# A change to a kernel

A Trainium2 kernel in raw Bass. Each change is traced through the code before it is run; then its result is given, and at the end why.

## The inputs

From the reference program:

~~~python
D_MODEL = 1024
BATCH = 1
SEQ = 512
DEPTH = 1
HEAD_DIM = 64
FOX_HEADS = 8
FOX_W = FOX_HEADS * HEAD_DIM
CONV_WIDTH = 512
CONV_K = 3
NSA_HEADS = 8
NSA_KV_GROUPS = 2
NSA_W = NSA_HEADS * HEAD_DIM
NSA_KV_W = NSA_KV_GROUPS * HEAD_DIM
CMP_LEN = 32
CMP_STRIDE = 16
SEL_LEN = 64
SEL_TOP = 16
WIN = 512
Q_BLOCK = 128
D_FF = 2816
FFN_CONV_K = 3
N_BRANCH = 3
EPS = 1e-6
NEG_INF = -1e30
FORCE_BONUS = 1e4
IN_SIZES = (D_MODEL, D_MODEL, D_MODEL,
            FOX_W, FOX_W, FOX_W, FOX_HEADS,
            CONV_WIDTH, CONV_WIDTH, CONV_WIDTH,
            NSA_W,
            NSA_KV_W, NSA_KV_W,
            NSA_KV_W, NSA_KV_W,
            NSA_KV_W, NSA_KV_W,
            NSA_HEADS * 3)
IN_DIM = sum(IN_SIZES)
FOX_F_OFFSET = 3 * D_MODEL + 3 * FOX_W
kernel_name = 'hybrid_fox_shortconv_nsa_block'
~~~

The reference program's inputs, by name, type and shape:

~~~text
x: float32 [1, 512, 1024]
norm_mix_g: float32 [1, 1024]
w_in: float32 [1, 1024, 7456]
b_in: float32 [1, 7456]
cmp_pe_k: float32 [1, 32, 64]
cmp_w1_k: float32 [1, 2048, 64]
cmp_w2_k: float32 [1, 64, 64]
cmp_pe_v: float32 [1, 32, 64]
cmp_w1_v: float32 [1, 2048, 64]
cmp_w2_v: float32 [1, 64, 64]
sc_conv_w: float32 [1, 3, 512]
w_br_a: float32 [1, 512, 1024]
w_br_b: float32 [1, 512, 1024]
w_br_c: float32 [1, 512, 1024]
w_o: float32 [1, 1024, 1024]
norm_ffn_g: float32 [1, 1024]
w_up: float32 [1, 1024, 5632]
ffn_conv_w: float32 [1, 3, 2816]
w_down: float32 [1, 2816, 1024]
norm_final_g: float32 [1024]
~~~

## The kernel

This version passes the check below. Parts that the changes do not touch are left out, as marked.

~~~python
import concourse.bass as bass
from concourse import mybir
from contextlib import ExitStack
D_MODEL = 1024
SEQ = 512
HEAD_DIM = 64
FOX_HEADS = 8
NSA_HEADS = 8
BR_W = 512
D_FF = 2816
CMP_LEN = 32
CMP_STRIDE = 16
EPS = 1e-6
NEG = -8e30
SCALE = HEAD_DIM ** -0.5
P128 = 128
KT = D_MODEL // P128
QT = SEQ // P128
FT = D_FF // P128
PAIRS = FOX_HEADS // 2
CH = KT * P128
O_GA, O_GB, O_GC = 0, D_MODEL, 2 * D_MODEL
O_FQ = 3 * D_MODEL
O_FK = O_FQ + BR_W
O_FV = O_FK + BR_W
O_FF = O_FV + BR_W
O_CB = O_FF + FOX_HEADS
O_CC = O_CB + BR_W
O_CX = O_CC + BR_W
O_NQ = O_CX + BR_W
O_KC = O_NQ + BR_W
O_VC, O_KS, O_VS, O_KW, O_VW = (O_KC + P128 * n for n in range(1, 6))
O_NG = O_VW + P128
C_GATE = 0
C_FQ, C_FK = 24, 28
C_CB, C_CC, C_CX = 32, 36, 40
# ... lines 37 to 66 left out
N_BLK = SEQ // CMP_STRIDE
CZ_W = 2 * N_BLK + 2
HALF_R = CMP_STRIDE // 2
P_LEN = [P128 * (i + 1) for i in range(QT)]
P_OFF = [0, 128, 384, 768]
P_ALL = sum(P_LEN)
T_LEN = [SEQ - P128 * j for j in range(QT)]
T_OFF = [0, 512, 1024, 896]
def hybrid_block(nc, x, norm_mix_g, w_in, b_in, cmp_pe_k, cmp_w1_k, cmp_w2_k, cmp_pe_v, cmp_w1_v,
                 cmp_w2_v, sc_conv_w, w_br_a, w_br_b, w_br_c, w_o, norm_ffn_g, w_up, ffn_conv_w,
                 w_down, norm_final_g, out):
    F = mybir.dt.float32
    R = mybir.dt.float32r
# ... lines 80 to 86 left out
    with ExitStack() as ctx:
        def sb(name, shape, dt=F, scope=ctx):
            return scope.enter_context(nc.sbuf_tensor(name, shape, dt))
        def sem(name):
            return ctx.enter_context(nc.semaphore(name))
# ... lines 92 to 119 left out
        br_hi = sb("br_hi", [P128, 2 * PAIRS, SEQ], R)
        br_lo = sb("br_lo", [P128, 2 * PAIRS, SEQ], R)
# ... lines 122 to 126 left out
        vn = sb("vn", [P128, 2, 2, QT, P128], R, att)
# ... lines 128 to 135 left out
        pt_lo = sb("pt_lo", [P128, 2, P_ALL], R, att)
        pt_hi = sb("pt_hi", [P128, 2, P_ALL], R, att)
# ... lines 138 to 153 left out
        vc = sb("vc", [P128, 2, P128], R, att)
        cz = sb("cz", [P128, 2, HALF_R, CZ_W], F, att)
        hid_s = sb("hid_s", [HEAD_DIM, 2, CZ_W], F, att)
        hid_t = sb("hid_t", [HEAD_DIM, 2, 2 * N_BLK], F, att)
        hid_b = sb("hid_b", [HEAD_DIM, 2], F, att)
        hid_k = sb("hid_k", [HEAD_DIM, 2 * N_BLK], F, att)
        alibi = sb("alibi", [P128, 2, SEQ], F, att)
        pad_att = sb("pad_att", [P128, 16], F, att)
        with ExitStack() as s:
# ... lines 163 to 176 left out
            w1 = sb("w1", [P128, 2, HALF_R, 2, HEAD_DIM], F, s)
            w2k = sb("w2k", [HEAD_DIM, 2, P128], F, s)
            w2v = sb("w2v", [HEAD_DIM, HEAD_DIM], F, s)
            hid_v = sb("hid_v", [HEAD_DIM, 2, 2, 2 * N_BLK], F, s)
        with ExitStack() as s:
            g_c = sb("g_c", [P128, KT, SEQ], F, s)
            mix = sb("mix", [P128, KT, SEQ], F, s)
            c_hi = sb("c_hi", [P128, PAIRS, SEQ], R, s)
            c_lo = sb("c_lo", [P128, PAIRS, SEQ], R, s)
            g_a = sb("g_a", [P128, SEQ], F, s)
            g_b = sb("g_b", [P128, SEQ], F, s)
            o_s = sb("o_s", [P128, SEQ], F, s)
            o_t = sb("o_t", [P128, SEQ], F, s)
# ... lines 190 to 207 left out
        S = [ctx.enter_context(nc.psum_tensor(f"s_bank{n}", [P128, SEQ], F)) for n in range(5)]
        O = ctx.enter_context(nc.psum_tensor("o_bank", [P128, SEQ], F))
        Z = [ctx.enter_context(nc.psum_tensor(f"z_bank{n}", [P128, SEQ], F)) for n in range(2)]
        banks = [*S, O, *Z]
# ... lines 212 to 238 left out
        v2_ready = sem("v2_ready"); v2_hi = sem("v2_hi"); v2_lo = sem("v2_lo")
# ... lines 240 to 249 left out
        pt_ready = sem("pt_ready")
        pt_hi_done = sem("pt_hi_done")
        pt_lo_done = sem("pt_lo_done")
        pv_s_done = sem("pv_s_done")
        pv_done = sem("pv_done")
        o_hi_done = sem("o_hi_done"); o_lo_done = sem("o_lo_done")
        o_saved = sem("o_saved"); o_sum = sem("o_sum"); o_mid = sem("o_mid")
        cz_ready = sem("cz_ready"); hid_done = sem("hid_done"); hid_ready = sem("hid_ready"); hid_sum = sem("hid_sum")
        gelu_done = sem("gelu_done")
        cmp_done = sem("cmp_done"); cmp_hi = sem("cmp_hi"); cmp_lo = sem("cmp_lo")
# ... lines 260 to 278 left out
        x_bank = [S[4], O, Z[0], S[3], S[0], S[1], S[2], Z[1]]
        v2_bank = x_bank[0:QT]
        def pt_part(tile, b):
            if b < 4:
                return tile[:, b // 2, SEQ * (b % 2):SEQ * (b % 2) + SEQ], S[b][:, :]
            return tile[:, :, 2 * SEQ:P_ALL], S[4][:, :].rearrange("p (a q) -> p a q", a=2)
# ... lines 285 to 288 left out
        def load_v2_part(queue, n, logits):
            k0, k1 = V2_K[n]
            to = raw[:, n % 2, 0:V2_W * (k1 - k0)].rearrange("p (k m) -> p k m", m=V2_W)
            if logits:
                cols, done = ((V2_V, O_FF, FOX_HEADS), (V2_V + FOX_HEADS, O_NG, 3 * NSA_HEADS)), lg_loaded[n]
            else:
                cols, done = ((0, O_VS, P128), (P128, O_VW, P128)), raw_loaded[n % 2]
            for c, o, m in cols:
                queue.dma_start(to[:, :, c:c + m], w_k[:, k0:k1, o:o + m]).then_inc(done, 16)
        @block.sync
        def _(sp):
# ... lines 300 to 309 left out
            def load_nq(n, slot, t):
                raw_free(n)
                for g in range(2):
                    sp.dma_start(view(slot, KT)[:, :, 64 * g:64 * g + 64],
                                 w_k[:, :, ds(O_NQ + 256 * g + HEAD_DIM * t, HEAD_DIM)]).then_inc(raw_loaded[slot], 16)
# ... lines 315 to 321 left out
            rows = [(0, 32, b_in[O_GA:O_FV]), (C_CB, 12, b_in[O_CB:O_NQ]),
# ... lines 323 to 330 left out
            for c, n, src in rows:
                sp.dma_start(rows1[c:c + n, :], src.rearrange("(r m) -> r m", m=P128)).then_inc(rows_loaded, 16)
            for g in range(2):
                sp.dma_start(rows1[C_NQ:C_NQ + PAIRS, 64 * g:64 * g + 64],
                             b_in[O_NQ + 256 * g:O_NQ + 256 * g + 256].rearrange("(r m) -> r m", m=HEAD_DIM)) \
                    .then_inc(rows_loaded, 16)
            sp.dma_start(rows1[C_PEK:C_PEK + CMP_LEN, 0:HEAD_DIM], cmp_pe_k[0]).then_inc(rows_loaded, 16)
            sp.dma_start(rows2[C_PEV:C_PEV + CMP_LEN, 0:HEAD_DIM], cmp_pe_v[0]).then_inc(rows_loaded, 16)
# ... lines 339 to 365 left out
            def fox_loads(i, last):
                n = N_FOX + 6 * i
                def load_w1(b):
                    for s in range(2):
                        for h in range(2):
                            sp.dma_start(w1[64 * s:64 * s + 64, b, ds(2 * i, 2), h, :],
                                         (cmp_w1_k, cmp_w1_v)[b][0].rearrange("(h s r d) m -> h s d r m", h=2, s=2, d=HEAD_DIM)
# ... lines 373 to 382 left out
                if last:
# ... lines 384 to 401 left out
            def load_yc(n, m):
                raw_free(n)
                for g in range(2):
                    sp.dma_start(view(n % 2, 4)[64 * g:64 * g + 64, :, :],
                                 w_br[2].rearrange("(g t d) n -> g d t n", g=2, d=HEAD_DIM)[g, :, :, P128 * m:P128 * (m + 2)]) \
# ... lines 407 to 462 left out
            for t in range(QT):
                for h, done in enumerate((y_low, y_high)):
                    sp.wait_ge(done, t + 1)
                    cols = slice(BR_W * h, BR_W * h + BR_W)
                    sp.dma_start(out_v[:, t, cols], y_out[:, t, cols]).then_inc(y_stored, 16)
            sp.wait_ge(y_stored, 32 * QT)
        @block.gpsimd
        def _(pool):
            def split_lo(slot, n, wide=CH):
                pool.wait_ge(hi_split, n + 1)
                pool.tensor_tensor(w_lo[:, slot, 0:wide], raw[:, slot, 0:wide], w_hi[:, slot, 0:wide].bitcast(F), ALU.subtract) \
                    .then_inc(lo_split, 1)
            pool.memset(rows1[:, HEAD_DIM:P128], 0.0).then_inc(rows_zero, 1)
            pool.memset(rows2[:, HEAD_DIM:P128], 0.0).then_inc(rows_zero, 1)
# ... lines 477 to 509 left out
            with pool.Fori(0, PAIRS) as i:
                n = N_FOX + 6 * i
                split_lo(0, n + 1)
                split_lo(1, n + 2)
                pool.wait_ge(masked, i + 1)
                pool.wait_ge(fbias_loaded, 16 * i + 16)
                for a in range(2):
                    pool.tensor_tensor(f_diag[:, a, :, :], f_bias[:, a, :].rearrange("p (t m) -> p t m", m=P128),
                                       tri[:, :].rearrange("p (o m) -> p o m", o=1).to_broadcast([P128, QT, P128]), ALU.add) \
                        .then_inc(diag_ready, 1)
                split_lo(0, n + 3)
                pool.wait_ge(vf_lo, QT)
# ... lines 522 to 528 stand in the diff
                split_lo(0, n + 5)
                split_lo(1, n + 6)
            assert N_NSA % 2 == 1 and N_END % 2 == 0
            for n in range(N_CMP + 1, N_NSA + 2):
                split_lo(n % 2, n)
            for a in range(2):
                pool.iota(alibi[:, a, :], [[1, SEQ]], base=P128 - SEQ, channel_multiplier=-1,
                          allow_small_or_imprecise_dtypes=True).then_inc(alibi_ready, 1)
            pool.wait_ge(alibi_ready, 2)
            pool.affine_select(out=alibi[:, :, :], in_=alibi[:, :, :], compare_op=ALU.is_ge, fill=64 * NEG,
                               base=SEQ - P128, pattern=[[0, 2], [-1, SEQ]], channel_multiplier=1).then_inc(alibi_ready, 1)
# ... lines 540 to 544 left out
            for m in range(KT):
                split_lo((N_WO + m + 2) % 2, N_WO + m + 2)
                if m:
                    pool.wait_ge(sq_done, m + 1)
                    pool.wait_ge(acc_done, m - 1)
                    pool.tensor_tensor(x_acc[:, :], x_acc[:, :], x_sq[:, m % 2, :], ALU.add).then_inc(acc_done, 1)
# ... lines 551 to 554 left out
            pool.tensor_tensor(last_lo[:, :], last_raw[:, :], last_hi[:, :].bitcast(F), ALU.subtract).then_inc(last_lo_done, 1)
            split_lo(1, N_END - 1)
        @block.tensor
        def _(pe):
            def mm3(out, w, r, first, last, onto=False):
                pe.matmul(out, w[0], r[0], start=first, stop=False, skip_group_check=onto)
                pe.matmul(out, w[0], r[1], start=False, stop=False, skip_group_check=onto)
                return pe.matmul(out, w[1], r[0], start=False, stop=last, skip_group_check=onto)
# ... lines 563 to 566 left out
            def project(slot, z, n, z_count, act=(h_hi, h_lo), ready=None):
                pe.wait_ge(z_free[z], z_count)
                pe.wait_ge(lo_split, n + 1)
                for k in range(KT):
                    if ready:
                        pe.wait_ge(ready, k + 1)
                    mm = mm3(Z[z][:, :], wt(slot, k), (act[0][:, k, :], act[1][:, k, :]), k == 0, k == KT - 1)
                mm.then_inc(tile_done, 1)
            def branch(slot, z, n, z_count, br, k0):
                pe.wait_ge(z_free[z], z_count)
                pe.wait_ge(lo_split, n + 1)
                for k in range(PAIRS):
                    mm = mm3(Z[z][:, :], wt(slot, k0 + k), (br_hi[:, br + k, :], br_lo[:, br + k, :]), k == 0, k == PAIRS - 1)
                mm.then_inc(tile_done, 1)
            def scores(kh, kl, pair, saved=None):
                def qk(tiles):
                    for part in range(3):
                        for a, i, place in tiles:
                            rows, toks = slice(64 * a, 64 * a + 64), slice(P128 * i, P128 * i + P128)
                            bank, col = place
                            mm = pe.matmul(banks[bank][:, col:col + P_LEN[i]], (q_hi, q_hi, q_lo)[part][rows, toks],
                                           (kh, kl, kh)[part][rows, 0:P_LEN[i]], start=(part == 0), stop=(part == 2))
                            if part == 2 and i != 2:
                                mm.then_inc(scored, 1)
# ... lines 591 to 599 left out
                else:
# ... lines 601 to 606 left out
                    pe.wait_ge(scored, 6 * pair + 3)
                    qk((t0[1], t1[0]))
            def transposes(pair):
                def pt(a, j, bank, col):
                    for i in range(j, QT):
                        mm = pe.transpose(S[bank][:, col + P128 * (i - j):col + P128 * (i - j + 1)],
                                          p_f[:, a, P_OFF[i] + P128 * j:P_OFF[i] + P128 * (j + 1)], ident[:, :])
                    return mm
                for a in range(2):
                    pe.wait_ge(normed, 2 * pair + a + 1)
                    pt(a, 0, 2 * a, 0).then_inc(pt_ready, 1)
                    pt(a, 1, 2 * a + 1, 0)
                    pt(a, 3, 2 * a + 1, T_LEN[1]).then_inc(pt_ready, 1)
# ... lines 620 to 632 stand in the diff
            def x_tile(k, t):
                return pe.transpose(x_bank[k][:, P128 * t:P128 * t + P128], x_n[:, t, P128 * k:P128 * k + P128], ident[:, :])
            pe.wait_ge(consts, 3)
            for t in range(QT - 1):
                pe.wait_ge(x_normed, t + 1)
                for k in range(KT - 1):
                    x_tile(k, t)
            pe.wait_ge(rows_loaded, 16 * 12)
            pe.transpose(Z[1][:, 0:N_COLS1], rows1[:, :], ident[0:N_COLS1, 0:N_COLS1])
            pe.transpose(Z[1][:, P128:P128 + N_COLS2], rows2[:, :], ident[0:N_COLS2, 0:N_COLS2]).then_inc(cols_t, 1)
            for k in range(KT - 1):
# ... lines 644 to 647 left out
            for t in range(QT):
                mm = x_tile(KT - 1, t)
            mm.then_inc(x_t, 1)
            for n, (k0, k1) in enumerate(V2_K):
                pe.wait_ge(lo_split, n + 1)
                for k in range(k0, k1):
# ... lines 654 to 657 left out
                    for t in range(QT):
                        if k == 0:
                            pe.wait_ge(h_lo_done, t + 1)
                        toks = slice(P128 * t, P128 * t + P128)
                        mm = mm3(v2_bank[t][:, 0:V2_W], (h_hi[:, k, toks], h_lo[:, k, toks]), w, k == 0, k == KT - 1)
                mm.then_inc(tile_done, 1)
            for n in range(N_V2, N_FOX):
                pe.wait_ge(lo_split, n + 1)
                for kk in range(2):
                    k = 2 * (n - N_V2) + kk
                    w = [p[:, n % 2, BR_W * kk:BR_W * kk + BR_W] for p in (w_hi, w_lo)]
                    for t in range(QT):
                        if k == 0 and t == QT - 1:
                            pe.wait_ge(v2_ready, 1)
                        toks = slice(P128 * t, P128 * t + P128)
                        mm = mm3(S[t][:, :], (h_hi[:, k, toks], h_lo[:, k, toks]), w, k == 0, k == KT - 1)
                mm.then_inc(tile_done, 1)
                if n == N_V2:
                    pe.wait_ge(lg_ready, QT)
                    for t in range(QT):
                        mm = pe.transpose(Z[1][0:32, P128 * t:P128 * t + P128], lg_t[:, t, :], ident[:, :])
                    mm.then_inc(fg_t, 1)
            project(1, 0, N_FOX, Z_FOX[0])
            with pe.Fori(0, PAIRS) as i:
# ... lines 682 to 687 left out
                pe.wait_ge(pt_lo_done, 5 * i + 1)
                pe.wait_ge(o_lo_done, i + 1)
# ... lines 690 to 700 left out
            for b in range(2):
                pe.wait_ge(cz_ready, 6 * b + 6)
                for r in range(HALF_R):
                    mm = pe.matmul(S[1 + b][:, 0:CZ_W], w1[:, b, r, :, :].rearrange("p h m -> p (h m)"), cz[:, b, r, :],
                                   start=(r == 0), stop=(r == HALF_R - 1))
                mm.then_inc(hid_done, 1)
            project(N_NSA % 2, 0, N_NSA, Z_NSA[0])
            pe.wait_ge(gelu_done, 1)
            for g in range(2):
                mm = pe.matmul(S[4][:, N_BLK * g:N_BLK * g + N_BLK], w2k[:, g, :], hid_k[:, N_BLK * g:N_BLK * g + N_BLK],
                               start=True, stop=True)
            mm.then_inc(cmp_done, 1)
            pe.wait_ge(gelu_done, 5)
            for g in range(2):
                mm = pe.matmul(O[:, 64 * g:64 * g + 64], hid_v[:, g, :, :].rearrange("p d c -> p (d c)"), w2v[:, :], start=True, stop=True)
            mm.then_inc(cmp_done, 1)
            def nsa_pair(i, first):
                n, z = N_NSA + 8 * i, 5 * i
                z0, z1 = Z_NSA[0] + z, Z_NSA[1] + z
                if not first:
# ... lines 721 to 723 left out
                pe.wait_ge(pt_lo_done, 5 * (PAIRS + 2 * i) + 1)
                pe.wait_ge(o_lo_done, PAIRS + i + 1)
                pe.wait_ge(cmp_lo, 3)
                scores(nk_hi[:, 2, :], nk_lo[:, 2, :], PAIRS + 2 * i)
                for t in range(QT):
                    toks = slice(P128 * t, P128 * t + P128)
                    to = (S[0], O)[t // 2][:, P_LEN[1] + P128 * (t % 2):P_LEN[1] + P128 * (t % 2) + P128]
                    pe.matmul(to, q_hi[:, toks], kc[:, :, :].rearrange("p s c -> p (s c)"), start=True, stop=False)
                    mm = pe.matmul(to[:, 0:2 * N_BLK], q_lo[:, toks], kc_hi, start=False, stop=True)
                mm.then_inc(c_scored, 1)
# ... lines 734 to 739 left out
                for t in range(QT):
                    mm = pe.transpose(O[:, P128 * t:P128 * t + P128], c_d[:, t, :, :].rearrange("p d c -> p (d c)"), ident[:, :])
                mm.then_inc(c_t, 1)
                project(1, 1, n + 4, z1 + 2)
                pe.wait_ge(c_t_lo, i + 1)
                for a, to in enumerate((O, S[0])):
                    pe.matmul(to[:, :], vc[:, a, :], c_pt[:, :], start=True, stop=False)
                product(vn[:, 0, :, :, :], PAIRS + 2 * i, (False, False), (False, True)).then_inc(pv_s_done, 1)
# ... lines 748 to 753 left out
                product(vn[:, 1, :, :, :], PAIRS + 2 * i + 1, (False, True), (True, True)).then_inc(pv_done, 1)
# ... lines 755 to 758 left out
            for kind, m in MIX_ORDER:
# ... lines 760 to 762 left out
                else:
                    pe.wait_ge(lo_split, n + 1)
                    for mt in range(2):
                        pe.wait_ge(z_free[tau % 2], Z_MIX[tau % 2] + tau // 2)
                        for k in range(PAIRS):
                            pe.wait_ge(o_lo_done, PAIRS + k + 1 + 1)
                            mm = mm3(Z[tau % 2][:, :], wt(n % 2, k, 4, P128 * mt), (c_hi[:, k, :], c_lo[:, k, :]),
                                     k == 0, k == PAIRS - 1)
                        mm.then_inc(tile_done, 1)
                        tau += 1
                n += 1
            for m in range(KT):
                project((N_WO + m) % 2, m % 2, N_WO + m, Z_WO[m % 2] + m // 2, (br_hi, br_lo),
# ... lines 776 to 778 left out
            pe.matmul(S[4][:, :], ones[:, :], x_acc[:, :], start=True, stop=True).then_inc(ss_done, 1)
# ... lines 780 to 783 left out
            def down(j, t, h, whi, wlo, first, last):
                toks, cols = slice(P128 * t, P128 * t + P128), slice(BR_W * h, BR_W * h + BR_W)
                return mm3(banks[2 * t + h][:, :], (act_hi[:, j, toks], act_lo[:, j, toks]), (whi[:, cols], wlo[:, cols]), first, last,
                           j >= FT // 2)
            for j in range(FT - 2):
# ... lines 789 to 791 left out
                for t in range(QT):
                    for h in range(2):
# ... lines 794 to 797 left out
                        mm = down(j, t, h, w_hi[:, n % 2, :], w_lo[:, n % 2, :], j == 0, j == FT // 2 - 1)
                        if j == FT // 2 - 1 and (t, h) != (QT - 1, 1):
                            mm.then_inc(down_half, 1)
                mm.then_inc(tile_done, 1)
# ... lines 802 to 810 left out
        def _(act):
            def split_hi(slot, n, tiles):
# ... lines 813 to 817 left out
                if tiles:
                    act.wait_ge(tile_done, tiles)
                act.activation(w_hi[:, slot, 0:wide], raw[:, slot, 0:wide], ACT.Copy).then_inc(hi_split, 1)
            def split_hi_in_loop(slot, loads, tiles):
                act.wait_ge(raw_loaded[slot], 32 * loads)
                act.wait_ge(tile_done, tiles)
                act.activation(w_hi[:, slot, :], raw[:, slot, :], ACT.Copy).then_inc(hi_split, 1)
            def evac_hi(dst, src, done, bias=0.0):
                act.activation(dst, src, ACT.Identity, bias=bias).then_inc(done, 1)
            def exponentials(pair, a):
                act.wait_ge(neg_ready, pair + 1)
# ... lines 829 to 831 left out
            def pt_high(pair):
                for b in range(5):
                    act.wait_ge(pt_ready, 5 * pair + b + 1)
                    dst, src = pt_part(pt_hi, b)
                    act.activation(dst, src, ACT.Copy).then_inc(pt_hi_done, 1)
# ... lines 837 to 845 left out
            split_hi(0, 0, 0)
            act.wait_ge(cols_ready, 2)
            for k in range(KT):
                act.wait_ge(x_t, k + 1)
                act.activation(h_hi[:, k, :], x_bank[k][:, :], ACT.Copy, scale=cols1[:, C_GMIX + k:C_GMIX + k + 1]).then_inc(h_hi_done, 1)
                if k == 4:
                    split_hi(1, 1, 0)
            split_hi(0, 2, 1)
            split_hi(1, 3, 2)
            split_hi(0, 4, 3)
            act.wait_ge(v2_ready, 3)
# ... lines 857 to 863 stand in the diff
            act.activation(lg_t[:, :, FOX_HEADS:], lg_t[:, :, FOX_HEADS:], ACT.Tanh, scale=0.5).then_inc(ng_tanh, 1)
            split_hi(1, 5, 4)
            act.wait_ge(fe_step, 1)
            act.activation(fe[:, :], fe[:, :], ACT.Exp).then_inc(fe_step, 1)
            act.wait_ge(fe_step, 2)
            act.activation(fe[:, :], fe[:, :], ACT.Ln, bias=1.0).then_inc(fe_step, 1)
            split_hi(0, 6, 5)
            split_hi(1, 7, 6)
            split_hi(0, 8, N_FOX)
            act.activation(act_cell[:, 5:6], eps_c[:, :], ACT.Exp)
            for t in range(QT):
                act.wait_ge(vf_ready, t + 1)
                act.activation(fv_hi[:, t, :], v_f[:, t, :], ACT.Copy).then_inc(vf_hi, 1)
            def gate_c(m, z, tiles):
                act.wait_ge(tile_done, tiles)
# ... lines 879 to 883 left out
            def fox_pair(i, last):
# ... lines 885 to 900 left out
                act.activation(conv_u[:, :], conv_t[:, 2:SEQ + 2], ACT.Copy, scale=cols1[:, ds(C_SC + 8 + i, 1)]).then_inc(conv_w2, 1)
                act.wait_ge(tile_done, T + 6)
                evac_hi(nk_hi[:, i, :], Z[1][:, :], nk_hi_done, cols1[:, ds(C_NK + i, 1)])
                split_hi_in_loop(0, L + 8, T + 6)
                act.wait_ge(conv_step, 3 * i + 3 + 1)
                act.activation(br_hi[:, PAIRS + i, :], conv_c[:, :], ACT.Copy).then_inc(conv_hi, 1)
                pt_high(i)
                if last:
                    act.wait_ge(vpad, 4 * PAIRS)
                    gate_c(4, 0, T_CMP + 1)
                    split_hi(N_NSA % 2, N_NSA, T_CMP + 1)
                else:
                    fox_q(i + 1)
# ... lines 914 to 920 stand in the diff
            fox_pair(PAIRS - 1, True)
            gate_c(5, 1, T_CMP + 2)
            split_hi((N_NSA + 1) % 2, N_NSA + 1, T_NSA)
            act.activation(act_cell[:, 1:2], eps_c[:, :], ACT.Gelu_apprx_tanh)
            for b, dst in enumerate(([(hid_k[:, :], slice(0, 2 * N_BLK))],
                                     [(hid_v[:, g, d, N_BLK * g:N_BLK * g + N_BLK], slice(N_BLK * g, N_BLK * g + N_BLK))
                                      for g in range(2) for d in range(2)])):
                act.wait_ge(hid_sum, 2 * b + 2)
                for d, cols in dst:
                    act.activation(d, hid_t[:, b, cols], ACT.Gelu_apprx_tanh, bias=hid_b[:, b:b + 1]).then_inc(gelu_done, 1)
            act.activation(act_cell[:, 2:3], eps_c[:, :], ACT.Exp)
            def nsa_q(i):
                T, L = T_NSA + 10 * i, 4 * i + N_NSA // 2
                act.wait_ge(tile_done, T + 1)
                evac_hi(q_hi[:, :], Z[0][:, :], q_hi_done, cols1[:, ds(C_NQ + i, 1)])
                split_hi_in_loop(1, L + 2, T + 1)
            nsa_q(0)
            act.wait_ge(cmp_done, 1)
            act.activation(kc_hi, S[4][:, 0:2 * N_BLK], ACT.Copy).then_inc(cmp_hi, 1)
# ... lines 940 to 946 stand in the diff
                if not first:
                    split_hi_in_loop(0, L + 2, T)
                    nsa_q(i)
                def tanh_gate(dst, z, col):
                    act.activation(dst, Z[z][:, :], ACT.Tanh, bias=half_b[:, col], scale=0.5).then_inc(z_free[z], 1)
                act.wait_ge(z_free[1], z1 - 1)
                act.wait_ge(tile_done, T + 2)
                tanh_gate(g_a[:, :], 1, ds(2 * i, 1))
                split_hi_in_loop(0, L + 3, T + 2)
                exponentials(PAIRS + 2 * i, 0)
                exponentials(PAIRS + 2 * i, 1)
# ... lines 958 to 966 left out
                act.activation(c_pt[:, :], O[:, :], ACT.Copy).then_inc(c_t_hi, 1)
# ... lines 968 to 972 left out
                act.activation(o_s[:, :], S[0][:, :], ACT.Copy).then_inc(o_saved, 1)
                exponentials(PAIRS + 2 * i + 1, 0)
                exponentials(PAIRS + 2 * i + 1, 1)
                act.wait_ge(gb_used, 2 * i + 1 + 1)
                act.wait_ge(tile_done, T + 7)
                tanh_gate(g_b[:, :], 0, ds(8 + 2 * i + 1, 1))
                split_hi_in_loop(0, L + 5, T + 7)
                split_hi_in_loop(1, L + 5, T + 9)
                pt_high(PAIRS + 2 * i + 1)
                act.wait_ge(tile_done, T + 10)
                tanh_gate(g_c[:, i, :], 1, ds(16 + i, 1))
# ... lines 984 to 990 stand in the diff
            def mix_high(m):
                act.wait_ge(mix_done, m + 1)
                act.activation(br_hi[:, m, :], mix[:, m, :], ACT.Copy, scale=0.5).then_inc(mix_hi, 1)
            n, tau = N_MIX, 0
            pending = []
            for kind, m in MIX_ORDER:
                split_hi((n + 1) % 2, n + 1, T_MIX + tau)
                for mt in pending:
                    mix_high(mt)
                pending = []
# ... lines 1001 to 1011 left out
            for m in range(KT):
                split_hi((N_WO + m) % 2, N_WO + m + 2, T_WO + m + 1)
                act.wait_ge(z_free[m % 2], Z_WO[m % 2] + m // 2 + 1)
                act.activation(h_hi[:, m, :], x2[:, m, :], ACT.Copy, scale=cols1[:, C_GFFN + m:C_GFFN + m + 1]).then_inc(xg_hi, 1)
# ... lines 1016 to 1019 left out
            act.activation(rstd[:, :], S[4][:, :], ACT.Sqrt, bias=eps_c[:, :], scale=1.0 / D_MODEL).then_inc(rs_sqrt, 1)
            split_hi(N_UP % 2, N_UP + 2, T_UP + 1)
            act.activation(act_cell[:, 3:4], eps_c[:, :], ACT.Silu)
            def up_pair(i):
# ... lines 1024 to 1028 left out
                act.activation(u_c[:, :], u_t[:, 2:SEQ + 2], ACT.Copy, scale=cols2[:, ds(C_FFN + 2 * FT + i, 1)]).then_inc(u_w2, 1)
# ... lines 1030 to 1036 left out
                act.activation(act_hi[:, i, :], u_c[:, :], ACT.Copy).then_inc(act_hi_done, 1)
# ... lines 1038 to 1045 left out
            act.activation(last_hi[:, :], last_raw[:, :], ACT.Copy).then_inc(last_hi_done, 1)
# ... lines 1047 to 1055 left out
            def scale_low(t):
                act.wait_ge(y_gained, t + 1)
                act.wait_ge(y_rs, t + 1)
                act.activation(y_out[:, t, 0:BR_W], y_out[:, t, 0:BR_W], ACT.Copy, scale=stat[:, 3, t:t + 1]).then_inc(y_low, 1)
# ... lines 1060 to 1067 left out
        def _(dve):
            def sub_lo(dst, src, bias, hi, done):
                dve.scalar_tensor_tensor(dst, src, bias, hi.bitcast(F), ALU.add, ALU.subtract).then_inc(done, 1)
            def pt_low(pair):
                for b in range(5):
                    dve.wait_ge(pt_hi_done, 5 * pair + b + 1)
                    if b == 0:
                        dve.wait_ge(pt_ready, 5 * pair + 5)
                    dst, src = pt_part(pt_lo, b)
                    hi, _ = pt_part(pt_hi, b)
                    dve.tensor_tensor(dst, src, hi.bitcast(F), ALU.subtract).then_inc(pt_lo_done, 1)
# ... lines 1079 to 1082 left out
            def mask_tile(a, i, k0, k1, bias, top, at=score_at):
                bank, col, _ = at[a, i]
                return dve.tensor_tensor_reduce(p_f[:, a, P_OFF[i] + k0:P_OFF[i] + k1], banks[bank][:, col + k0:col + k1],
                                                bias, SCALE, -3e38, ALU.add, ALU.max, top)
            def wait_scores(pair, a, i, at=score_at):
                n = at[a, i][2]
                if (a, i) in ((0, 3), (0, 2), (1, 3), (1, 2), (0, 1)):
                    dve.wait_ge(scored, 6 * pair + n)
                    dve.memset(wait_cell[:, n - 1:n], 0.0)
            def invert(pair, a):
                dve.wait_ge(exp_done, 8 * pair + 4 * a + 4)
# ... lines 1094 to 1099 left out
            for done in (pt_lo_done, o_lo_done, masked, conv_step, conv_lo, gb_used, act_lo_done, u_step):
                dve.sem_inc(done, 1)
            dve.memset(eps_c[:, :], EPS).then_inc(eps_ready, 1)
            for t in range(QT):
# ... lines 1104 to 1107 left out
                for p in range(parts):
                    cols = slice(D_MODEL // parts * p, D_MODEL // parts * (p + 1))
                    dve.tensor_scalar(x_n[:, t, cols], x_in[:, t, cols], stat[:, 3, t:t + 1], None, ALU.mult).then_inc(x_normed, 1)
# ... lines 1111 to 1113 left out
            for k in range(KT):
                dve.wait_ge(h_hi_done, k + 1)
                dve.scalar_tensor_tensor(h_lo[:, k, :], x_bank[k][:, :], cols1[:, C_GMIX + k:C_GMIX + k + 1],
                                         h_hi[:, k, :].bitcast(F), ALU.mult, ALU.subtract).then_inc(h_lo_done, 1)
            dve.wait_ge(cols_ready, 1)
            dve.tensor_scalar(half_b[:, :], cols1[:, C_GATE:C_GATE + 24], 0.5, None, ALU.mult)
            dve.wait_ge(small_loaded, 16 * 5)
            dve.wait_ge(tile_done, N_V2)
            for t in (3, 0, 1, 2):
                dve.tensor_tensor(lg_t[:, t, :], v2_bank[t][:, V2_V:V2_W], vb[:, BR_W + V2_V:BR_W + V2_W], ALU.add).then_inc(lg_ready, 1)
                dve.tensor_tensor(v2_f[:, t, :, :].rearrange("p b d -> p (b d)"), v2_bank[t][:, 0:V2_V], vb[:, BR_W:BR_W + V2_V], ALU.add) \
                    .then_inc(z_free[0] if t == 2 else v2_ready, 1)
            dve.wait_ge(z_free[1], 1)
            dve.scalar_tensor_tensor(fe[:, :], fg[:, :], -1.0, fg[:, :], ALU.mult, ALU.min).then_inc(fe_step, 1)
            dve.wait_ge(v2_ready, 3)
# ... lines 1129 to 1137 stand in the diff
            dve.wait_ge(fe_step, 3)
            dve.scalar_tensor_tensor(fe[:, :], fg[:, :], 0.0, fe[:, :], ALU.min, ALU.subtract).then_inc(fe_step, 1)
            dve.wait_ge(consts, 5)
            dve.wait_ge(fe_step, 4)
            dve.tensor_tensor_scan(fe[:, :], f_one[:, :], fe[:, :], 0.0, ALU.mult, ALU.add).then_inc(fe_step, 1)
            dve.wait_ge(fe_step, 5)
            dve.tensor_scalar(fe[:, :], fe[:, :], -1.0 / SCALE, None, ALU.mult).then_inc(fe_step, 1)
            dve.wait_ge(tile_done, N_FOX)
            for t in range(QT):
                dve.tensor_tensor(v_f[:, t, :], S[t][:, :], vb[:, 0:BR_W], ALU.add).then_inc(vf_ready, 1)
            for t in range(QT):
                dve.wait_ge(vf_hi, t + 1)
                dve.tensor_tensor(fv_lo[:, t, :], v_f[:, t, :], fv_hi[:, t, :].bitcast(F), ALU.subtract).then_inc(vf_lo, 1)
# ... lines 1151 to 1153 left out
            def fox_pair(i, last):
# ... lines 1155 to 1176 left out
                dve.scalar_tensor_tensor(conv_t[:, 2:SEQ + 2], Z[0][:, :], cols1[:, ds(C_CX + i, 1)], conv_c[:, :],
                                         ALU.add, ALU.mult).then_inc(z_free[0], 1)
# ... lines 1179 to 1181 left out
                for tap in (1, 0):
                    dve.scalar_tensor_tensor(conv_u[:, :], conv_t[:, tap:SEQ + tap], cols1[:, ds(C_SC + 4 * tap + i, 1)], conv_u[:, :],
                                             ALU.mult, ALU.add).then_inc(conv_step, 1)
                    dve.wait_ge(conv_step, 3 * i + 2 - tap + 1)
                dve.tensor_tensor(conv_c[:, :], conv_u[:, :], conv_b[:, :], ALU.mult).then_inc(conv_step, 1)
                dve.wait_ge(nk_hi_done, i + 1)
                sub_lo(nk_lo[:, i, :], Z[1][:, :], cols1[:, ds(C_NK + i, 1)], nk_hi[:, i, :], z_free[1])
                dve.wait_ge(conv_hi, i + 1)
                dve.tensor_tensor(br_lo[:, PAIRS + i, :], conv_c[:, :], br_hi[:, PAIRS + i, :].bitcast(F), ALU.subtract).then_inc(conv_lo, 1)
                pt_low(i)
                if not last:
                    fox_q_lo(i + 1)
                else:
# ... lines 1195 to 1207 stand in the diff
                    to = slice(64 * s, 64 * s + 64)
                    for g in range(2):
                        rows = slice(64 * g, 64 * g + 64)
                        hi, lo = (t[rows, b, :].bitcast(F).rearrange("p (c s r) -> p s r c", s=2, r=HALF_R)[:, s, :, :] for t in (nk_hi, nk_lo))
                        dve.tensor_tensor(cz[to, b, :, N_BLK * g:N_BLK * g + N_BLK], hi, lo, ALU.add).then_inc(cz_ready, 1)
                    dve.tensor_copy(cz[to, b, :, 2 * N_BLK:CZ_W],
                                    pe_cols[0:64, pe_col:pe_col + CMP_LEN].rearrange("p (h s r) -> p s r h", h=2, s=2)[:, s, :, :]) \
                        .then_inc(cz_ready, 1)
            fox_q_lo(0)
            with dve.Fori(0, PAIRS - 1) as i:
                fox_pair(i, False)
            fox_pair(PAIRS - 1, True)
            dve.wait_ge(alibi_ready, 3)
            for a in range(2):
                dve.tensor_scalar(alibi[:, a, :], alibi[:, a, :], 0.5 ** (1 + 4 * a) / SCALE, None, ALU.mult).then_inc(alibi_scaled, 1)
            for b in range(2):
                dve.wait_ge(hid_done, b + 1)
                dve.tensor_copy(hid_s[:, b, :], S[1 + b][64:P128, 0:CZ_W]).then_inc(hid_ready, 1)
            for b in range(2):
                dve.wait_ge(hid_ready, b + 1)
                dve.tensor_tensor(hid_t[:, b, :], S[1 + b][0:64, 0:2 * N_BLK], hid_s[:, b, 1:2 * N_BLK + 1], ALU.add).then_inc(hid_sum, 1)
                dve.tensor_tensor(hid_b[:, b:b + 1], S[1 + b][0:64, 2 * N_BLK:2 * N_BLK + 1], hid_s[:, b, 2 * N_BLK + 1:CZ_W], ALU.add).then_inc(hid_sum, 1)
# ... lines 1230 to 1238 stand in the diff
                z0, z1 = Z_NSA[0] + 5 * i, Z_NSA[1] + 5 * i
                def softmax_scores(pair, at):
                    for a, t in at:
                        if at is score_at and (a, t) == (0, 1):
                            dve.wait_ge(c_scored, i + 1)
                            dve.memset(wait_cell[:, 4:5], 0.0)
                        wait_scores(pair, a, t, at)
                        op = mask_tile(a, t, 0, P_LEN[t], alibi[:, a, SEQ - P_LEN[t]:SEQ], mx[:, a, t:t + 1], at)
                    op.then_inc(masked, 1)
                    dve.wait_ge(masked, pair + 1 + 1)
                    dve.tensor_scalar(neg_mx[:, :, :], mx[:, :, :], -1.0, None, ALU.mult).then_inc(neg_ready, 1)
                def gated_norm(pair, br):
                    for a in range(2):
                        invert(pair, a)
                        dve.wait_ge(inv_ready, 4 * pair - 2 * PAIRS + 2 * a + 1)
                        g = gates[:, br, 4 * a:4 * a + 4, :][:, ds(i, 1), :].rearrange("p h t -> p (h t)")
                        dve.tensor_tensor(p_inv[:, a, :], p_inv[:, a, :], g, ALU.mult).then_inc(inv_ready, 1)
                        dve.wait_ge(inv_ready, 4 * pair - 2 * PAIRS + 2 * a + 2)
# ... lines 1257 to 1263 left out
                c_o = [bank[:, P_LEN[1]:SEQ].rearrange("p (t s c) -> p s t c", s=2, c=2 * N_BLK) for bank in (S[0], O)]
                cp_t, cb_t = (c[:, :, :, :].rearrange("p t a c -> p t (a c)") for c in (c_p, c_bias))
                for h in range(2):
                    dve.scalar_tensor_tensor(cp_t[:, 2 * h:2 * h + 2, :], c_o[h][:, 1, :, :], SCALE, cb_t[:, 2 * h:2 * h + 2, :],
                                             ALU.mult, ALU.add).then_inc(c_half, 1)
                for h in range(2):
                    dve.wait_ge(c_half, 2 * i + h + 1)
                    op = dve.scalar_tensor_tensor(cp_t[:, 2 * h:2 * h + 2, :], c_o[h][:, 0, :, :], SCALE, cp_t[:, 2 * h:2 * h + 2, :],
                                                  ALU.mult, ALU.add)
# ... lines 1273 to 1276 left out
                dve.tensor_tensor(cp, cp, c_mx[:, :, :].rearrange("p t (a o) -> p (t a) o", o=1).to_broadcast([P128, 2 * QT, CMP_LEN]),
                                  ALU.subtract).then_inc(c_step, 1)
                gated_norm(PAIRS + 2 * i, 1)
                dve.wait_ge(c_exp, i + 1)
                dve.tensor_reduce(c_sum[:, :, :].rearrange("p t a -> p (t a)"), cp, AX.X, ALU.add).then_inc(c_red, 1)
# ... lines 1282 to 1293 left out
                def gated(m, t, z_a, z_b):
                    dve.wait_ge(z_free[1], z_a)
                    dve.wait_ge(tile_done, t + 1)
                    dve.scalar_tensor_tensor(mix[:, m, :], g_a[:, :], 1.0, Z[1][:, :], ALU.add, ALU.mult).then_inc(z_free[1], 1)
                    dve.wait_ge(z_free[0], z_b)
                    dve.wait_ge(tile_done, t + 2)
                    dve.scalar_tensor_tensor(g_b[:, :], g_b[:, :], 1.0, Z[0][:, :], ALU.add, ALU.mult).then_inc(z_free[0], 1)
                    dve.wait_ge(z_free[1], z_a + 1)
                    dve.wait_ge(z_free[0], z_b + 1)
                    dve.tensor_tensor(mix[:, m, :], mix[:, m, :], g_b[:, :], ALU.add).then_inc(gb_used, 1)
# ... lines 1304 to 1306 left out
                low = slice(64, P128)
                dve.tensor_tensor(c_pt[low, :], O[low, :], c_pt[low, :].bitcast(F), ALU.subtract).then_inc(c_t_lo, 1)
                dve.wait_ge(pv_s_done, i + 1)
                softmax_scores(PAIRS + 2 * i + 1, score_at_local)
                dve.wait_ge(masked, PAIRS + 2 * i + 2 + 1)
                dve.tensor_scalar(alibi[:, :, :], alibi[:, :, :], 0.5, None, ALU.mult).then_inc(c_step, 1)
                dve.tensor_scalar(c_bias[:, :, :, :], c_bias[:, :, :, :], 0.5, None, ALU.mult).then_inc(c_step, 1)
                dve.wait_ge(c_step, 5 * i + 5)
                gated_norm(PAIRS + 2 * i + 1, 2)
                gated(2 * i + 1, T + 7, z1 + 3, z0 + 4)
                pt_low(PAIRS + 2 * i + 1)
# ... lines 1318 to 1334 stand in the diff
                    tau += 1
                    continue
                for mt in (m, m + 1):
                    z = tau % 2
                    dve.wait_ge(z_free[z], Z_MIX[z] + tau // 2)
                    dve.wait_ge(tile_done, T_MIX + tau + 1)
                    g = g_c[:, mt, :]
                    dve.scalar_tensor_tensor(g, g, 1.0, Z[z][:, :], ALU.add, ALU.mult).then_inc(z_free[z], 1)
                    dve.wait_ge(z_free[z], Z_MIX[z] + tau // 2 + 1)
                    dve.tensor_tensor(mix[:, mt, :], mix[:, mt, :], g, ALU.add).then_inc(mix_done, 1)
                    tau += 1
                for mt in (m, m + 1):
                    dve.wait_ge(mix_hi, mt + 1)
                    dve.scalar_tensor_tensor(br_lo[:, mt, :], mix[:, mt, :], 0.5, br_hi[:, mt, :].bitcast(F),
                                             ALU.mult, ALU.subtract).then_inc(mix_lo, 1)
            for m in range(KT):
# ... lines 1351 to 1356 left out
                dve.tensor_tensor(x2[:, m, :], Z[z][:, :], x2[:, m, :], ALU.add).then_inc(z_free[z], 1)
                dve.wait_ge(z_free[z], Z_WO[z] + m // 2 + 1)
                dve.wait_ge(xg_hi, m + 1)
                dve.scalar_tensor_tensor(h_lo[:, m, :], x2[:, m, :], cols1[:, C_GFFN + m:C_GFFN + m + 1], h_hi[:, m, :].bitcast(F),
                                         ALU.mult, ALU.subtract).then_inc(xg_lo, 1)
# ... lines 1362 to 1367 left out
            with dve.Fori(0, FT) as i:
# ... lines 1369 to 1375 left out
                for tap in (1, 0):
                    dve.scalar_tensor_tensor(u_c[:, :], u_t[:, tap:SEQ + tap], cols2[:, ds(C_FFN + FT * tap + i, 1)], u_c[:, :],
                                             ALU.mult, ALU.add).then_inc(u_step, 1)
# ... lines 1379 to 1385 left out
                dve.tensor_tensor(act_lo[:, i, :], u_c[:, :], act_hi[:, i, :].bitcast(F), ALU.subtract).then_inc(act_lo_done, 1)
            def add_residual(t, h):
                cols = slice(BR_W * h, BR_W * h + BR_W)
# ... lines 1389 to 1392 left out
                dve.tensor_tensor(banks[2 * t + h][:, :], banks[2 * t + h][:, :], x2_t[:, t, cols], ALU.add).then_inc(y_added, 1)
            def gain_low(t):
                dve.wait_ge(y_sqd, 2 * t + 1)
                dve.tensor_scalar(stat[:, 2, t:t + 1], stat[:, 0, t:t + 1], 1.0 / D_MODEL, EPS, ALU.mult, ALU.add).then_inc(y_ms, 1)
# ... lines 1397 to 1431 left out
~~~

## The check

Each version is built for the chip and then run in the instruction-level simulator with its race detector on. The run must end, and the outputs must be finite and agree with the reference within bounds. A version can fail by a data race, a semaphore race, a deadlock, NaN or inf, wrong values, a read of memory that it has not written, or a refusal by the build. The simulator fills memory that was never written with NaN and refuses most reads of bytes that still belong to an earlier tile.

## Change 1, to the kernel above

~~~diff
--- before.py
+++ after.py
@@ -522,7 +522,7 @@
                 pool.wait_ge(pv_done, i + 1)
                 for lo, src in enumerate((fv_hi, fv_lo)):
                     for a in range(2):
-                        c = 64 * (a ^ lo)
+                        c = 64 * lo
                         pool.tensor_copy(vp[:, a, :, c:c + 64],
                                          src[:, :, ds(P128 * i + 64 * a, 64)].bitcast(F)).then_inc(vpad, 1)
                 split_lo(1, n + 4)
@@ -620,13 +620,19 @@
                 pt(0, 2, 4, 0)
                 pt(1, 2, 4, T_LEN[2]).then_inc(pt_ready, 1)
             def product(v, pair, first, last):
-                for b, tiles in enumerate((((0, 0),), ((0, 1), (0, 3)), ((1, 0),), ((1, 1), (1, 3)), ((0, 2), (1, 2)))):
+                def high(a, j):
+                    return pe.matmul((O, S[0])[a][:, P128 * j:SEQ], v[:, a, j, :], pt_hi[:, a, T_OFF[j]:T_OFF[j] + T_LEN[j]],
+                                     start=first[a] and j == 0, stop=last[a] and j == 2)
+                for b, tiles in enumerate((((0, 0),), ((0, 1),), ((1, 0),), ((1, 1),), ((0, 3), (1, 3)))):
                     pe.wait_ge(pt_lo_done, 5 * pair + b + 1 + 1)
                     for a, j in tiles:
-                        o = T_OFF[j]
-                        to = (O, S[0])[a][:, P128 * j:SEQ]
-                        pe.matmul(to, v[:, a, j, :], pt_hi[:, a, o:o + T_LEN[j]], start=first[a] and j == 0, stop=False)
-                        mm = pe.matmul(to, v[:, a, j, :], pt_lo[:, a, o:o + T_LEN[j]], start=False, stop=last[a] and j == 2)
+                        high(a, j)
+                for j in (3, 2, 1, 0):
+                    for a in range(2):
+                        pe.matmul((O, S[0])[a][0:HEAD_DIM, P128 * j:SEQ], v[:, a, j, 0:HEAD_DIM],
+                                  pt_lo[:, a, T_OFF[j]:T_OFF[j] + T_LEN[j]], start=False, stop=False)
+                for a in range(2):
+                    mm = high(a, 2)
                 return mm
             for done in (pv_done, c_t):
                 pe.sem_inc(done, 1)
@@ -857,7 +863,7 @@
             act.wait_ge(z_free[0], 1)
             act.wait_ge(consts, N_CONST)
             for a in range(2):
-                act.activation(vn[:, :, a, :, 64 * a:64 * a + 64],
+                act.activation(vn[:, :, a, :, 0:64],
                                v2_f[:, :, :, 64 * a:64 * a + 64].rearrange("p t b d -> p b t d"), ACT.Copy).then_inc(v2_hi, 1)
             act.wait_ge(fg_t, 1)
             act.activation(fg[:, :], Z[1][0:FOX_HEADS, :], ACT.Copy).then_inc(z_free[1], 1)
@@ -914,7 +920,7 @@
                 act.wait_ge(pv_done, i + 1 + 1)
                 for a, acc in enumerate((O, S[0])):
                     rows = slice(64 * a, 64 * a + 64)
-                    act.activation(br_hi[rows, i, :], acc[rows, :], ACT.Copy).then_inc(o_hi_done, 1)
+                    act.activation(br_hi[rows, i, :], acc[0:64, :], ACT.Copy).then_inc(o_hi_done, 1)
             fox_q(0)
             with act.Fori(0, PAIRS - 1) as i:
                 fox_pair(i, False)
@@ -940,7 +946,7 @@
             act.wait_ge(cmp_done, 2)
             for a in range(2):
                 cols = slice(64 * a, 64 * a + 64)
-                act.activation(vc[:, a, cols], O[:, cols], ACT.Copy).then_inc(cmp_hi, 1)
+                act.activation(vc[:, a, 0:64], O[:, cols], ACT.Copy).then_inc(cmp_hi, 1)
             def nsa_pair(i, first):
                 T, L = T_NSA + 10 * i, 4 * i + N_NSA // 2
                 z0, z1 = Z_NSA[0] + 5 * i, Z_NSA[1] + 5 * i
@@ -984,7 +990,7 @@
                 act.wait_ge(pv_done, PAIRS + i + 1 + 1)
                 act.activation(c_hi[0:64, i, :], O[0:64, :], ACT.Copy).then_inc(o_hi_done, 1)
                 act.wait_ge(o_sum, 2 * i + 1)
-                act.activation(c_hi[64:P128, i, :], o_s[64:P128, :], ACT.Copy).then_inc(o_hi_done, 1)
+                act.activation(c_hi[64:P128, i, :], o_t[64:P128, :], ACT.Copy).then_inc(o_hi_done, 1)
             nsa_pair(0, True)
             with act.Fori(1, PAIRS) as i:
                 nsa_pair(i, False)
@@ -1129,9 +1135,9 @@
             dve.wait_ge(z_free[0], 1)
             for a in range(2):
                 dve.wait_ge(v2_hi, a + 1)
-                dve.tensor_tensor(vn[:, :, a, :, 64 - 64 * a:P128 - 64 * a],
+                dve.tensor_tensor(vn[:, :, a, :, 64:P128],
                                   v2_f[:, :, :, 64 * a:64 * a + 64].rearrange("p t b d -> p b t d"),
-                                  vn[:, :, a, :, 64 * a:64 * a + 64].bitcast(F), ALU.subtract).then_inc(v2_lo, 1)
+                                  vn[:, :, a, :, 0:64].bitcast(F), ALU.subtract).then_inc(v2_lo, 1)
             dve.wait_ge(ng_tanh, 1)
             dve.tensor_scalar(gates[:, :, :, :], lg_t[:, :, FOX_HEADS:].rearrange("p t (h b) -> p b h t", b=3),
                               0.5, 0.5, ALU.mult, ALU.add).then_inc(gates_ready, 1)
@@ -1195,13 +1201,13 @@
                     dve.wait_ge(z_free[1], Z_CMP[1])
                     group_rows(0, C_PEK, cols1)
                     group_rows(1, C_PEV, cols2)
-                halves = ((O, slice(0, 64), slice(64, P128)), (S[0], slice(64, P128), slice(0, 64)))
-                for a, (acc, rows, others) in enumerate(halves):
+                halves = ((O, slice(0, 64)), (S[0], slice(64, P128)))
+                for a, (acc, rows) in enumerate(halves):
                     dve.wait_ge(o_hi_done, 2 * i + a + 1)
-                    dve.tensor_tensor(br_lo[rows, i, :], acc[rows, :], br_hi[rows, i, :].bitcast(F), ALU.subtract).then_inc(o_mid, 1)
-                for a, (acc, rows, others) in enumerate(halves):
+                    dve.tensor_tensor(br_lo[rows, i, :], acc[0:64, :], br_hi[rows, i, :].bitcast(F), ALU.subtract).then_inc(o_mid, 1)
+                for a, (acc, rows) in enumerate(halves):
                     dve.wait_ge(o_mid, 2 * i + a + 1)
-                    op = dve.tensor_tensor(br_lo[rows, i, :], acc[others, :], br_lo[rows, i, :].bitcast(F), ALU.add)
+                    op = dve.tensor_tensor(br_lo[rows, i, :], acc[64:P128, :], br_lo[rows, i, :].bitcast(F), ALU.add)
                 op.then_inc(o_lo_done, 1)
             def group_rows(b, pe_col, pe_cols):
                 for s in range(2):
@@ -1230,9 +1236,9 @@
             dve.wait_ge(cmp_hi, 1)
             dve.tensor_tensor(kc_lo, S[4][:, 0:2 * N_BLK], kc_hi.bitcast(F), ALU.subtract).then_inc(cmp_lo, 1)
             for a in range(2):
-                cols, others = slice(64 * a, 64 * a + 64), slice(64 - 64 * a, P128 - 64 * a)
+                cols = slice(64 * a, 64 * a + 64)
                 dve.wait_ge(cmp_hi, 3)
-                dve.tensor_tensor(vc[:, a, others], O[:, cols], vc[:, a, cols].bitcast(F), ALU.subtract).then_inc(cmp_lo, 1)
+                dve.tensor_tensor(vc[:, a, 64:P128], O[:, cols], vc[:, a, 0:64].bitcast(F), ALU.subtract).then_inc(cmp_lo, 1)
             dve.wait_ge(alibi_scaled, 2)
             with dve.Fori(0, PAIRS) as i:
                 T = T_NSA + 10 * i
@@ -1318,17 +1324,17 @@
                 top, low = slice(0, 64), slice(64, P128)
                 dve.wait_ge(pv_done, PAIRS + i + 1 + 1)
                 dve.wait_ge(o_saved, i + 1)
+                dve.tensor_tensor(o_t[low, :], S[0][top, :], o_s[top, :], ALU.add).then_inc(o_sum, 1)
                 dve.tensor_tensor(o_s[low, :], S[0][low, :], o_s[low, :], ALU.add).then_inc(o_sum, 1)
-                dve.tensor_tensor(o_t[low, :], S[0][top, :], o_s[top, :], ALU.add).then_inc(o_sum, 1)
                 dve.wait_ge(o_hi_done, 2 * PAIRS + 2 * i + 1)
                 dve.tensor_tensor(c_lo[top, i, :], O[top, :], c_hi[top, i, :].bitcast(F), ALU.subtract).then_inc(o_mid, 1)
                 dve.wait_ge(o_hi_done, 2 * PAIRS + 2 * i + 2)
-                dve.tensor_tensor(c_lo[low, i, :], o_s[low, :], c_hi[low, i, :].bitcast(F), ALU.subtract).then_inc(o_mid, 1)
+                dve.tensor_tensor(c_lo[low, i, :], o_t[low, :], c_hi[low, i, :].bitcast(F), ALU.subtract).then_inc(o_mid, 1)
                 dve.wait_ge(o_mid, 2 * PAIRS + 2 * i + 1)
                 dve.tensor_tensor(c_lo[top, i, :], O[low, :], c_lo[top, i, :].bitcast(F), ALU.add)
                 dve.wait_ge(o_mid, 2 * PAIRS + 2 * i + 2)
                 dve.wait_ge(o_sum, 2 * i + 2)
-                dve.tensor_tensor(c_lo[low, i, :], o_t[low, :], c_lo[low, i, :].bitcast(F), ALU.add).then_inc(o_lo_done, 1)
+                dve.tensor_tensor(c_lo[low, i, :], o_s[low, :], c_lo[low, i, :].bitcast(F), ALU.add).then_inc(o_lo_done, 1)
             tau = 0
             for kind, m in MIX_ORDER:
                 if kind == "gc":
~~~

### Trace

1. The hunks in order.
   - Pool: the column offset of `vp` goes from `64 * (a ^ lo)` to `64 * lo`.
   - PE `product`: the hi matmuls come first. The `pt_lo` matmuls use only `v[..., 0:HEAD_DIM]` and rows 0:64 of O and S[0]. The two j=2 hi matmuls come last.
   - ACT `vn`: the high part goes to columns 0:64 for both a.
   - ACT FoX: `br_hi` is read from `acc[0:64]`.
   - ACT `vc`: the high part goes to columns 0:64.
   - ACT NSA: the low half of `c_hi` is read from `o_t`.
   - DVE `vn`: the remainder goes to columns 64:128.
   - DVE FoX: `br_lo` reads `acc[0:64]`, then `acc[64:P128]`.
   - DVE `vc`: the remainder goes to columns 64:128.
   - DVE NSA: `o_t` is computed first, and the roles of `o_s` and `o_t` swap.

2. `vp`. With lo=0, `fv_hi` goes to columns 0:64 for a=0 and a=1. With lo=1, `fv_lo` goes to 64:128. Four copies cover all 128 columns of both a and still give four `vpad` increments per trip, 16 in all, which agrees with `act.wait_ge(vpad, 4 * PAIRS)`. Reuse of `vp` is held by `pool.wait_ge(pv_done, i + 1)`. With the opening `pe.sem_inc`, trip 1 needs the increment of product 0. Whether that increment still sits on the last reader of `vp` is settled in step 4.

3. `product`, dependencies. `T_OFF` = [0,512,1024,896] and `T_LEN` = [512,384,256,128]. Part b=0 is a=0 columns 0:512 (j=0). Part b=1 is a=0 columns 512:1024, holding j=1 (512:896) and j=3 (896:1024). Parts 2 and 3 are the same for a=1. Part 4 is columns 1024:1280 (j=2) of both. The new loop issues high(0,0) after part 0, high(0,1) after part 1, high(1,0) after part 2, high(1,1) after part 3, and high(0,3), high(1,3) after part 4. Each `pt_lo_done` count implies its `pt_hi` part, since DVE waits on `pt_hi_done` before the subtraction. Is any `pt_lo` part read early? No: all `pt_lo` matmuls follow the b=4 wait, `5 * pair + 6`, which with the opening increment means five parts of this pair. high(a,2) also follows it.

4. Is completion still signalled by the last access? `return mm` gives high(1,2), the last matmul issued. The Trainium skill's TensorE page says MATMULs start and complete in program order, so `pv_done` and `pv_s_done` cover every read of v, `pt_hi` and `pt_lo`. S[0] also holds transposed part 0 until DVE has read it. The first write of S[0] in `product` is high(1,0), after the waits for parts 0 to 2, so that read is finished. The sooner `vc` matmul into S[0] keeps its place; the wait before it is unchanged, and the lines between are left out.

5. Accumulation flags. For a bank with first[a] true, high(a,0) covers 128 partitions and columns 0:512 with `start=True` and is that bank's first matmul. All others have `start=False`. The `pt_lo` matmuls hit rows 0:64, which are whole quadrants 0 and 1, where the bits of all columns are already set, so they add. For NSA the `vc` matmul opens O and S[0] with start over the full bank. The selected product adds to both and closes S[0]; the local product adds to O and restarts S[0] at high(1,0). Would a group stay open in quadrants 2 and 3 after a half-height stop? No: the stop is on high(a,2), which spans all 128 partitions, and every `pt_lo` matmul has `stop=False`. Its column range 256:512 matches the range of the old stopping matmul. The operand shapes are K=128, M=64, N at most 512, with output starting at partition 0, an allowed tile position.

6. Arithmetic of the product. Rows 0:64 receive v_hi·(P_hi+P_lo) and rows 64:128 receive v_lo·P_hi. Each j=0..3 appears once as hi and once as lo per a: hi 0,1,3,2 and lo 3,2,1,0. Only v_lo·P_lo is lost, a product of two rounding remainders, as the kernel's own `mm3` also omits. That is not large enough to suggest a miss.

7. `vn`. ACT fills `[:, :, a, :, 0:64]` from `v2_f` columns 64a:64a+64, and DVE fills 64:128 after `v2_hi` reaches a+1. Source and both destinations are 2×4×64 per partition. All columns of both branches and both a are written. Increment counts are unchanged.

8. `vc`. `O[:, cols]` still takes group a. The high part lands in 0:64; DVE waits for `cmp_hi` 3 (one for kc, two for vc) and writes the remainder to 64:128. The contraction rows are (d c), with `hid_v` written for both d, while `c_pt` carries hi in its top half and remainder in its low half. Output rows 0:64 are therefore the high v product and 64:128 the remainder, the same layout as step 6. Thus the addition in O and S[0] mixes like with like.

9. FoX evacuation. ACT copies `O[0:64]` to `br_hi[0:64]` and `S[0][0:64]` to `br_hi[64:128]`. The second moves from start partition 0 to 64, both quadrant starts; the Trainium skill states no rule that ties a ScalarE output's start partition to its input's. DVE does the same kind of shift in `hid_s`, from `S[1 + b][64:P128, ...]` into a 64-row tile, but that is VectorE, so ScalarE support remains a small residual risk. DVE then subtracts with PSUM start 0 and SBUF start 64; only one tensor input is in SBUF, so the different-quadrant hazard for two SBUF inputs does not arise. Finally `acc[64:P128]` is added for both a after `o_mid` 2i+a+1. Bank overlap: DVE reads O after `o_hi_done` 2i+1 while ACT may be on S[0], and it reads S[0] only after 2i+2. No bank is shared at one time.

10. NSA evacuation, i=0. ACT saved all 128 rows of S[0] in `o_s`. DVE waits for `pv_done` and `o_saved`, writes `o_t[low] = S[0][top] + o_s[top]` (the high total) with `o_sum` 1, then `o_s[low] = S[0][low] + o_s[low]` (the remainder total) with `o_sum` 2. ACT waits `2 * i + 1` = 1 and reads `o_t[low]`. Could this value be met before `o_t` is complete? The first increment now belongs to `o_t`, and VectorE's queue is strict FIFO, so the moved order fits the moved read. The swap of the two lines is required by ACT's changed source and is present.

11. The DVE reads after that. `c_lo[low] = o_t[low] - c_hi[low]` follows `o_hi_done` 2·PAIRS+2, which ACT posts only after seeing `o_sum` 1, so `o_t` is visible. The last addition of `o_s[low]` follows `o_sum` 2 and `o_mid`. Both SBUF inputs start at partition 64 in each. For i=3, `o_sum` thresholds are 7 and 8, out of eight increments.

12. Reuse in the next trip. `o_t[low]` of i+1 is written after `o_hi_done` and `o_mid` closed its ACT and DVE readers. `o_s` is overwritten by ACT after `pv_s_done` i+1; PE reached that only past `pe.wait_ge(o_lo_done, PAIRS + i + 1)`, which needs the final addition of the preceding trip. The `o_s[top]` reader was itself awaited through `o_sum` before that addition. The top half, O[top] then O[low], is unchanged and already matched the new layout.

13. Weighing. Every producer of the v layout (`vp`, `vn`, `vc`) and every printed consumer of O and S[0] that did not already match the new layout moved together. The riskiest access is ACT's new read of `o_t[64:P128]`, closed by the reordered `.then_inc(o_sum, 1)` on the `o_t` line. The half-height matmul in an open group is next, closed by the full-height high(a,2) stop. Residual risk lies in the ScalarE partition shift and the group check. The forecast is that the version passes.

Verdict before the run: it passes the check (chance of passing: 88 in 100).

### Result

The version passed the check. It also gave the right result on a Trainium2 chip.

## Why change 1 passed

A near version failed with a data race:

~~~text
PsumBankConflict: PSUM bank conflict (core 0): PE WRITE(s_bank0) and the earlier DVE READ(s_bank0) both use PSUM bank 0, partitions 0-31, and nothing orders them: the earlier instruction is DVE instruction #99 and engine PE is only synchronized with DVE instructions through #96.
Prior Instruction I-4663 : DVE TensorTensor wait:S[pt_ready]>=R[DVE_tmp_4660] out=[dt.float32r@pt_lo_set:[[2560, 128], [1, 512]]] in=[dt.float32@s_bank0_set:[[512, 128], [1, 512]], dt.float32@pt_hi_set:[[2560, 128], [1, 512]]] op=AluOpType.subtract  update:S[pt_lo_done]++1
[cut]
~~~

From that version to this one:

~~~diff
--- before.py
+++ after.py
@@ -621,16 +621,17 @@
                 pt(1, 2, 4, T_LEN[2]).then_inc(pt_ready, 1)
             def product(v, pair, first, last):
-                for b, tiles in enumerate((((0, 0),), ((0, 1),), ((1, 0),), ((1, 1),), ((0, 2), (1, 2), (0, 3), (1, 3)))):
-                    pe.wait_ge(pt_hi_done, 5 * pair + b + 1)
+                def high(a, j):
+                    return pe.matmul((O, S[0])[a][:, P128 * j:SEQ], v[:, a, j, :], pt_hi[:, a, T_OFF[j]:T_OFF[j] + T_LEN[j]],
+                                     start=first[a] and j == 0, stop=last[a] and j == 2)
+                for b, tiles in enumerate((((0, 0),), ((0, 1),), ((1, 0),), ((1, 1),), ((0, 3), (1, 3)))):
+                    pe.wait_ge(pt_lo_done, 5 * pair + b + 1 + 1)
                     for a, j in tiles:
-                        o = T_OFF[j]
-                        pe.matmul((O, S[0])[a][:, P128 * j:SEQ], v[:, a, j, :], pt_hi[:, a, o:o + T_LEN[j]],
-                                  start=first[a] and j == 0, stop=False)
-                pe.wait_ge(pt_lo_done, 5 * pair + 5 + 1)
+                        high(a, j)
                 for j in (3, 2, 1, 0):
                     for a in range(2):
-                        o = T_OFF[j]
-                        mm = pe.matmul((O, S[0])[a][0:HEAD_DIM, P128 * j:SEQ], v[:, a, j, 0:HEAD_DIM], pt_lo[:, a, o:o + T_LEN[j]],
-                                       start=False, stop=last[a] and j == 0)
+                        pe.matmul((O, S[0])[a][0:HEAD_DIM, P128 * j:SEQ], v[:, a, j, 0:HEAD_DIM],
+                                  pt_lo[:, a, T_OFF[j]:T_OFF[j] + T_LEN[j]], start=False, stop=False)
+                for a in range(2):
+                    mm = high(a, 2)
                 return mm
             for done in (pv_done, c_t):
~~~

The easiest place to break is `product`'s first write to S[0]. `pt_part` gives part 0 as `S[b][:, :]`, so DVE's `pt_low` reads S[0] for `pt_lo` part 0. For a = 1 the matmuls then write `(O, S[0])[a]`. Those two accesses need a semaphore between them, because the PSUM page of the Trainium skill requires guarding by bank and quadrant.

In this version each part is preceded by `pe.wait_ge(pt_lo_done, 5 * pair + b + 1 + 1)`. Allowing for the opening `dve.sem_inc`, the wait at b = 0 already means that DVE's subtraction of part 0 has completed. `high(1, 0)`, at b = 2, comes later still.

The near version waited there on `pt_hi_done`, which only ScalarE increments. Its `pt_lo_done` wait came after all the hi matmuls. The message shows the consequence: PE WRITE(s_bank0) against a DVE subtract that reads `s_bank0_set` and updates `pt_lo_done`, with PE synchronized only through #96 while the read is #99. The message names no exact matmul; `high(1, 0)`'s counterpart is likely.

The half-height `pt_lo` matmuls add to columns already opened by a full-height matmul: `high(a, 0)` where first[a] is true, otherwise the `vc` matmul. The final `high(a, 2)` spans all 128 partitions and carries any stop.

The trace in hindsight. The forecast was right. Step 4 decided it: S[0]'s first `product` write follows the waits for parts 0 to 2. Where first[1] is true, that is also the write that opens the bank; when the `vc` matmul opens S[0], its order rests on left-out lines, as step 4 admits. Step 12 is right that `pe.wait_ge(o_lo_done, PAIRS + i + 1)` needs the final addition of the preceding trip, but its statement "`o_s` is overwritten by ACT after `pv_s_done` i+1" rests on a left-out wait. That statement is unproved, not false. The pass, and the right result on a chip, settle the doubts of steps 9 and 13 about ScalarE's partition shift and the group check.

To carry over. When matmuls are reordered into a PSUM bank that another engine still reads as a source, check that the wait before the first write counts or implies that reader's own completions, here `pt_lo_done` and not `pt_hi_done`.
